# A change to a kernel

A Trainium2 kernel in raw Bass. Each change is traced through the code before it is run; then its result is given, and at the end why.

## The inputs

From the reference program:

~~~python
D_MODEL = 1024
BATCH = 1
SEQ = 512
DEPTH = 1
CHUNK = 64
Q_BLOCK = 128
GLA_HEADS = 4
GLA_DK = 128
GLA_DV = 256
GLA_RANK = 16
GLA_TAU = 16.0
GLA_QK = GLA_HEADS * GLA_DK
GLA_V = GLA_HEADS * GLA_DV
FOX_HEADS = 8
FOX_HD = 128
FOX_W = FOX_HEADS * FOX_HD
N_EXPERTS = 32
TOP_K = 4
D_FF = 1024
SWIGLU_LIMIT = 7.0
SWIGLU_ALPHA = 1.702
MOE_BLOCK = 128
LN_EPS = 1e-5
DEEPNORM_ALPHA = (2 * DEPTH) ** 0.25
DEEPNORM_BETA = (8 * DEPTH) ** -0.25
IN_SPLITS = (GLA_QK, GLA_QK, GLA_V, GLA_RANK, GLA_V, FOX_W, FOX_W, FOX_W, FOX_HEADS, D_MODEL, D_MODEL)
IN_COLS = sum(IN_SPLITS)
kernel_name = "gla_fox_gated_hybrid_moe_deepnorm"
_drawn_inputs = setup_inputs
def setup_inputs(seed: int = 0) -> dict:
    key = jax.random.key(seed)
    ks = jax.random.split(key, 24)
    L, D, E = DEPTH, D_MODEL, N_EXPERTS
    nrm = lambda k, shape: jax.random.normal(k, shape, jnp.float32)
    col_scale = np.ones((IN_COLS,), np.float32)
    off = 2 * GLA_QK
    col_scale[off:off + GLA_V] = DEEPNORM_BETA
    off = 2 * GLA_QK + GLA_V + GLA_RANK + GLA_V + 2 * FOX_W
    col_scale[off:off + FOX_W] = DEEPNORM_BETA
    w_in = nrm(ks[1], (L, D, IN_COLS)) * (D ** -0.5) * jnp.asarray(col_scale)
    return {
        "x": nrm(ks[0], (BATCH, SEQ, D)),
        "ln_in_g": 1.0 + 0.02 * nrm(ks[2], (D,)),
        "ln_in_b": 0.02 * nrm(ks[3], (D,)),
        "w_in": w_in,
        "w_gla_gate_up": nrm(ks[4], (L, GLA_RANK, GLA_QK)) * (GLA_RANK ** -0.5),
        "b_gla_gate": 1.0 + 0.5 * nrm(ks[5], (L, GLA_QK)),
        "g_gla_norm": 1.0 + 0.02 * nrm(ks[6], (L, GLA_DV)),
        "b_forget": 4.0 + 0.5 * nrm(ks[7], (L, FOX_HEADS)),
        "w_gla_proj": nrm(ks[8], (L, GLA_V, D)) * (GLA_V ** -0.5) * DEEPNORM_BETA,
        "w_fox_proj": nrm(ks[9], (L, FOX_W, D)) * (FOX_W ** -0.5) * DEEPNORM_BETA,
        "w_out": nrm(ks[10], (L, D, D)) * (D ** -0.5) * DEEPNORM_BETA,
        "ln_mix_g": 1.0 + 0.02 * nrm(ks[11], (L, D)),
        "ln_mix_b": 0.02 * nrm(ks[12], (L, D)),
        "w_router": nrm(ks[13], (L, D, E)) * (D ** -0.5),
        "b_router": 0.01 * nrm(ks[14], (L, E)),
        "w_gate_up": nrm(ks[15], (L, E, D, 2 * D_FF)) * (D ** -0.5) * DEEPNORM_BETA,
        "b_gate_up": 0.02 * nrm(ks[16], (L, E, 2 * D_FF)),
        "w_down": nrm(ks[17], (L, E, D_FF, D)) * (D_FF ** -0.5) * DEEPNORM_BETA,
        "b_down": 0.02 * nrm(ks[18], (L, E, D)),
        "ln_ffn_g": 1.0 + 0.02 * nrm(ks[19], (L, D)),
        "ln_ffn_b": 0.02 * nrm(ks[20], (L, D)),
    }
def setup_inputs(seed=0):
    import zlib
    import numpy as np
    out = dict(_drawn_inputs(seed))
    spreads = {}
    factors = {'w_gla_gate_up': 4.491,
     'g_gla_norm': 29.232,
     'b_forget': 57.112,
     'b_router': 6.92,
     'b_gate_up': 8.0,
     'b_down': 6.319,
     'ln_ffn_g': 8.042,
     'ln_ffn_b': 8.362,
     'w_fox_proj': 3.687}
    for name, (base, spread) in spreads.items():
        noise = np.random.default_rng([zlib.crc32(name.encode()), seed]).standard_normal(out[name].shape)
        drawn = base * np.exp(spread * noise) if base else spread * noise
        out[name] = __import__('jax').numpy.asarray(drawn.astype(out[name].dtype))
    for name, factor in factors.items():
        out[name] = (out[name] * factor).astype(out[name].dtype)
    return out
~~~

## The kernel

This version passes the check below. Parts that the changes do not touch are left out, as marked.

~~~python
import numpy as np
import concourse.bass as bass
from concourse import mybir
ALU = mybir.AluOpType
ACT = mybir.ActivationFunctionType
F32 = mybir.dt.float32
F32R = mybir.dt.float32r
BF16 = mybir.dt.bfloat16
I32 = mybir.dt.int32
U32 = mybir.dt.uint32
AX_X = mybir.AxisListType.X
P = 128
D = 1024
T = 512
TT = T // P
KT = D // P
# ... lines 17 to 22 left out
E = 32
# ... lines 24 to 29 left out
OVMAX = 16
# ... lines 31 to 42 left out
RAW, SPL = 4, 3
XRAW, XSPL = 6, 4
HK = KT // 2
# ... lines 46 to 57 left out
NCD = len(DENSE)
# ... lines 59 to 67 left out
GUC, DNC = KT, 4
STEPC = GUC + DNC
# ... lines 70 to 78 left out
        self.engine, self.sem, self.start, self.used = engine, sem, start, 0
# ... lines 80 to 88 left out
def build(nc, a, out):
    base = -(-nc.sbuf_base // 128) * 128
    def at(name, kb, shape, dtype=F32):
        return nc.alloc_sbuf_tensor_at(name, shape, dtype, offset=base + int(kb * 1024))
# ... lines 93 to 134 left out
    h2 = at("h2", 80, [P, TT, D])
    lnmix_g = at("lnmix_g", 160, [P, D])
    lnmix_b = at("lnmix_b", 164, [P, D])
    h2T = at("h2T", 128, [P, KT, T])
# ... lines 139 to 144 left out
    ovflag = at("ovflag", 106, [3 * E, 1])
# ... lines 146 to 164 left out
    bd = at("bd", 108, [P, D])
    row_t = at("row_t", 108, [P, D])
# ... lines 167 to 173 stand in the diff
    wlo2 = at("wlo2", 112, [P, CE], F32R)
    slots = at("slots", 124, [P, TT, P], F32R)
    slots1 = at("slots1", 126, [P, TT, P], F32R)
    xT1_hi = at("xT1_hi", 176, [P, KT, P], F32R)
    xT1_lo = at("xT1_lo", 120, [P, KT, P], F32R)
    pre = at("pre", 144, [P, 2, CE])
    xg = at("xg", 144, [P, D])
    xT_hi = at("xT_hi", 148, [P, KT, P], F32R)
    xT_lo = at("xT_lo", 152, [P, KT, P], F32R)
    gate_t = at("gate_t", 156, [P, FF])
    up_t = at("up_t", 160, [P, FF])
    act_t = at("act_t", 164, [P, FF])
    aT_hi = at("aT_hi", 168, [P, KT, P], F32R)
# ... lines 187 to 192 stand in the diff
    incl = at("incl", 193, [P, P])
    strict = at("strict", 193.5, [P, P])
# ... lines 195 to 198 left out
    w_rt = at("w_rt", 197.5, [P, KT, E])
    sm_raw = at("sm_raw", 198.5, [P, KT, RANK + FH])
    sm_hi = at("sm_hi", 199.25, [P, KT, RANK + FH], F32R)
    sm_lo = at("sm_lo", 200, [P, KT, RANK + FH], F32R)
# ... lines 203 to 233 left out
    queue = vec(4, 2)
# ... lines 235 to 241 left out
    psA = nc.alloc_psum_tensor("psA", [P, 4, 512], F32)
    psX = nc.alloc_psum_tensor("psX", [P, 4, 512], F32)
    psD, psT = psX[:, 0:2, :], psX[:, 2:4, :]
    h_dram = nc.dram_tensor("h_dram", [T, D], F32, kind="Internal").ap()
    h2_dram = nc.dram_tensor("h2_dram", [T, D], F32, kind="Internal").ap()
    list_dram = nc.dram_tensor("list_dram", [P * LE, 2], F32, kind="Internal").ap()
    acc_dram = nc.dram_tensor("acc_dram", [T, D], F32, kind="Internal").ap()
    bgu_dram = nc.dram_tensor("bgu_dram", [2, E * 2 * FF], F32R, kind="Internal").ap()
    bgu_rows = bgu_dram.rearrange("s (e c) -> s e c", e=E)
    S = nc.alloc_semaphore
# ... lines 252 to 259 left out
    bias_out = S("bias_out")
    h_norm, h_turned, hT_hi_s, hT_lo_s, h_out, h_back = (
# ... lines 262 to 270 stand in the diff
    ds_done, st_ready, go_done, otok_ready, go_turned, gla_out = (
        S("ds_done"), S("st_ready"), S("go_done"), S("otok_ready"), S("go_turned"), S("gla_out"))
# ... lines 273 to 281 left out
    pre_in = [S(f"pre_in{n}") for n in range(2)]
# ... lines 283 to 292 stand in the diff
    bd_in, gt_done, gT_ready = S("bd_in"), S("gt_done"), S("gT_ready")
# ... lines 294 to 299 left out
    gu_done, up_ev = S("gu_done"), S("up_ev")
    gate_min, silu_done, act_ready = S("gate_min"), S("silu_done"), S("act_ready")
    aturn_done, aT_hi_s, aT_lo_s = S("aturn_done"), S("aT_hi_s"), S("aT_lo_s")
# ... lines 303 to 308 stand in the diff
    none_left, match_seq = S("none_left"), S("match_seq")
# ... lines 310 to 318 left out
    def bcast(vector, n=D):
# ... lines 320 to 338 left out
    def tile_no(i, c):
        return STEPC * (i - 1) + GUC + c
    def down_used(i):
# ... lines 342 to 347 stand in the diff
        ss = c % XSPL
        return (whi[:, ss, :], wlo[:, ss, :]) if ss < SPL else (whi2[:], wlo2[:])
# ... lines 350 to 357 left out
    def logits_at(t):
        return psA[:, 2, 0:E] if t == TT - 1 else psX[:, 1, t * E:(t + 1) * E]
# ... lines 360 to 362 left out
    def _(sp):
        def load_x(t):
            sp.dma_start(xt[:, t, :], x_tiles[t]).then_inc(x_in[t], 16)
        def load_params():
# ... lines 367 to 378 left out
            sp.dma_start(bias_raw[:], a["b_gate_up"][0].rearrange("e (q c) -> (e q) c", c=512)).then_inc(bias_in, 16)
# ... lines 380 to 439 left out
        sp.wait_ge(y_out, 16 * (E - 2))
        finish(0)
        sp.wait_ge(routed, 1)
# ... lines 443 to 456 left out
    def _(pool):
# ... lines 458 to 541 left out
        def gather(tables, turned):
# ... lines 543 to 548 left out
            pool.sem_inc(gathers, 1)
            g.indirect_dma_start(xg[:], None, h2_dram, bass.IndirectOffsetOnAxis(ap=gidx[:, 0:1], axis=0),
                                 bounds_check=token_bound, oob_is_err=False).then_inc(xg_in, 16)
        def scatter(i):
            pool.wait_ge(y_ready, i + 1)
            if isinstance(i, int) and i == 0:
                pool.wait_ge(acc_out, 16 * TT)
            else:
                pool.wait_ge(y_out, 16 * i)
            pool.sem_inc(scatters, 1)
            g.indirect_dma_start(acc_dram, bass.IndirectOffsetOnAxis(ap=didx[:, 0:1], axis=0), y_t[:], None,
                                 bounds_check=token_bound, oob_is_err=False, compute_op=ALU.add).then_inc(y_out, 16)
# ... lines 561 to 566 stand in the diff
            g.dma_start(bd[32 * r:32 * (r + 1), :], a["b_down"][0]).then_inc(bd_in, 16)
        for t in range(TT):
# ... lines 569 to 572 left out
        pool.wait_ge(gu_done, 1)
        load_bgu(1)
        gather(3, 2)
        list_tile(2)
        list_tile(3)
# ... lines 578 to 584 stand in the diff
            pool.wait_ge(ridx_ready, 1)
            pool.wait_ge(stage_ready, TT + t + 1)
            pool.wait_ge(y_out, 16 * (i - 1))
            g.indirect_dma_start(acc_dram, bass.IndirectOffsetOnAxis(ap=ridx[:, t:t + 1], axis=0), h2[:, t, :], None,
                                 bounds_check=token_bound, oob_is_err=False, compute_op=ALU.add).then_inc(bias_added, 16)
# ... lines 590 to 602 stand in the diff
            body(i, False)
        body(E - 2, False)
        pool.wait_ge(y_out, 16 * (E - 2))
# ... lines 606 to 620 left out
        with pool.If(count > 0):
# ... lines 622 to 624 left out
            pool.wait_ge(y_out, 16 * (E - 1))
            pool.sem_inc(scatters, 1)
            g.indirect_dma_start(acc_dram, bass.IndirectOffsetOnAxis(ap=ridx[:, 1:2], axis=0), y_t[:], None,
                                 bounds_check=token_bound, oob_is_err=False).then_inc(y_out, 16)
            with pool.Fori(0, count) as j:
                e = pool.value_load(ovtab[0:1, bass.ds(j, 1)], min_val=0, max_val=E - 1)
                gather(E + 4 + j, E + j)
                load_bgu(e)
# ... lines 633 to 637 left out
        pool.sem_inc(scatters, 1)
# ... lines 639 to 641 left out
    def _(act):
        s_ = nc.scalar
# ... lines 644 to 646 left out
        def dense_hi(c):
# ... lines 648 to 650 left out
            s_.copy(whi[:, c % SPL, :], raw[:, c % RAW, :]).then_inc(hi_ready, 1)
# ... lines 652 to 660 left out
        def x_root(t):
# ... lines 662 to 664 left out
            s_.activation(rstd[:, t:t + 1], asq[:, t:t + 1], ACT.Sqrt, bias=eps_c, scale=1.0 / D).then_inc(std_ready, 1)
        def h_hi(t):
            act.wait_ge(h_turned, t + 2)
            ps = psX[:, 2 * (t % 2):2 * (t % 2) + 2, :].rearrange("p b (k c) -> p (b k) c", k=4)
            s_.copy(hT_hi[:, :, t * P:(t + 1) * P], ps).then_inc(hT_hi_s, 1)
# ... lines 670 to 673 left out
        def row_stats(n, row, chain):
# ... lines 675 to 678 left out
            s_.activation(lstd[:, n:n + 1], lsum[:, 2 * n + 1:2 * n + 2], ACT.Sqrt, bias=eps_f,
                          scale=1.0 / D).then_inc(std_ready, 1)
        def final_stats(t, loaded, chain):
# ... lines 682 to 686 left out
            s_.activation(rstd[:, t:t + 1], asq[:, t:t + 1], ACT.Sqrt, bias=eps_f, scale=1.0 / D).then_inc(std_ready, 1)
# ... lines 688 to 694 left out
        s_.copy(lnin_g[:], psA[:, 0:2, :].rearrange("p b c -> p (b c)")).then_inc(lnin_ready, 1)
        h_hi_half(1)
        dense_hi(1)
        s_.copy(lnin_b[:], psA[:, 2:4, :].rearrange("p b c -> p (b c)")).then_inc(lnin_ready, 1)
# ... lines 699 to 707 left out
        s_.copy(sm_hi[:], sm_raw[:]).then_inc(small_hi, 1)
        act.wait_ge(bias_in, 16)
        s_.copy(bias_hi[:], bias_raw[:]).then_inc(small_hi, 1)
        def evacuate(c, half):
# ... lines 712 to 716 left out
            if kind in BY_TOKEN:
                if kind == "gv" and half == 0:
                    act.wait_ge(h_out, 16 * TT)
                for t in (2 * half, 2 * half + 1):
                    src = psA[:, t, :]
                    pair = j // 2
                    if kind == "fv":
                        ins = s_.copy(fv[:, 4 * pair:4 * pair + 4, t, :], src.rearrange("p (h c) -> p h c", h=4))
                    else:
                        ins = s_.copy({"gk": gk, "gv": gv}[kind][:, t, 512 * pair:512 * (pair + 1)], src)
                    if t % 2 == 0:
                        ins.then_inc(act_half, 1)
            else:
                i = 2 * j + half
                src = psA[:, bank, :]
# ... lines 732 to 737 left out
                elif kind == "fk":
                    ins = s_.copy(fqk[j % 2][:, 1, half, :], src)
# ... lines 740 to 744 left out
        def log_sigmoid_tail(dst, src):
            seq.link(s_.activation(dst, src, ACT.Abs))
            seq.link(s_.activation(dst, dst, ACT.Exp, scale=-1.0))
# ... lines 748 to 763 stand in the diff
                s_.copy(la_hi[:], la[:]).then_inc(la_ready, 1)
            if s in (8, 9):
# ... lines 766 to 774 left out
            if s == 11:
                act.wait_ge(tot_done, 2)
                s_.copy(decay.rearrange("p h (t j) -> p (h t) j", j=2),
# ... lines 778 to 792 left out
            if s == FSLOT:
                act.wait_ge(f_done, 1)
                s_.copy(fcum, psX[:, 0, 0:TT * FH].rearrange("p (t h) -> p t h", t=TT)).then_inc(f_evac, 1)
# ... lines 796 to 799 left out
            if 2 <= q < ATT_SLOTS + 2:
                for b, (h, t) in enumerate(attention_tiles(q - 2)):
                    act.wait_ge(at_out, 2 * (q - 2) + b + 1)
                    s_.copy(foxT[:, h, t * P:(t + 1) * P], psX[:, 2 + b, 0:P]).then_inc(at_evac, 1)
# ... lines 804 to 809 left out
            if 1 <= q < ATT_SLOTS + 1:
                for b, (h, t) in enumerate(attention_tiles(q - 1)):
                    act.wait_ge(at_turn, 2 * (q - 1) + b + 1)
                    n = P * (t + 1)
                    s_.copy(probsT[:, b, 0:n], psX[:, 2 + b, 0:n]).then_inc(at_probT, 1)
            if GRS0 <= s < GRS0 + 4:
# ... lines 816 to 819 left out
                s_.copy(gr_hi[:, pair, :], gr[:, pair, :]).then_inc(gr_hi_s, 1)
# ... lines 821 to 828 left out
        for u in range(4):
            pair = slice(2 * u, 2 * u + 2)
            s_.copy(hT_hi[:, pair, :], foxT[:, pair, :]).then_inc(fox_hi, 1)
        for c in range(NPROJ + 2, NCD):
            dense_hi(c)
        def mix_high(i):
            act.wait_ge(dve_half, 2 * (NCD - NPROJ) - KT + i + 1)
            s_.copy(mix_hi[:, i, :], mix[:, i, :]).then_inc(mix_hi_s, 1)
        for i in range(4):
            mix_high(i)
        for j in range(4):
            raw_wait(act, NCD + j)
            act.wait_ge(half_done, 2 * (NCD - SPL + j // 2 + 1))
            s_.copy(wo_high(j), raw[:, (NCD + j) % RAW, :]).then_inc(wo_hi_s, 1)
# ... lines 843 to 847 left out
        def tile_hi(slot, uses, n, c):
# ... lines 849 to 851 left out
            else:
                act.wait_ge(tile_used, n - XSPL + 1)
            s_.copy(xsplit(c)[0], xraw(slot)).then_inc(hi_ready, 1)
        def pre_hi(n):
# ... lines 856 to 860 left out
            s_.copy(xsplit(n)[0], pre[:, n, :]).then_inc(hi_ready, 1)
        def step_hi(i, c):
            tile_hi(tile_slot(c), tile_uses(i, c), tile_no(i, c), c)
        def h2_turned_out(t):
            for half in range(2):
                act.wait_ge(h2_turned, 2 * t + half + 1)
                ps = psX[:, 2 + half, :].rearrange("p (k c) -> p k c", k=4)
                s_.copy(h2T[:, 4 * half:4 * half + 4, t * P:(t + 1) * P], ps).then_inc(h2T_evac, 1)
        def logits_out(t):
# ... lines 870 to 872 left out
            s_.copy(logitsT[:], psX[:, 0, 0:P]).then_inc(lg_out, 1)
# ... lines 874 to 895 left out
        def turned_hi(done, count, dst, sem):
            act.wait_ge(done, count)
            ps = psT.rearrange("p b (k c) -> p (b k) c", k=4)
            s_.copy(dst[:], ps).then_inc(sem, 1)
# ... lines 900 to 905 stand in the diff
            s_.activation(y_t[:], psD.rearrange("p b c -> p (b c)"), ACT.Copy,
                          scale=queue[:, 0, 1:2]).then_inc(y_ready, 1)
        def y_evac(i, free, src=psD):
            act.wait_ge(tile_used, down_used(i))
# ... lines 910 to 914 left out
        s_.copy(xT_hi[:], psA[:, 0:2, :].rearrange("p b (k c) -> p (b k) c", k=4)).then_inc(xT_hi_s, 1)
# ... lines 916 to 918 left out
        s_.copy(gT[:], psX[:, 2, 0:P]).then_inc(gT_ready, 1)
        step_hi(1, 0)
        turned_hi(xt_done, 2, xT1_hi, xT_hi_s)
# ... lines 922 to 927 left out
        for c in range(XSPL + 3, STEPC):
# ... lines 929 to 934 stand in the diff
        turned_hi(aturn_done, 2, aT_hi, aT_hi_s)
# ... lines 936 to 940 left out
        def body(i):
            second = isinstance(i, int) and i == 2
            for c in range(XSPL, STEPC):
# ... lines 944 to 947 left out
                if second and c == 9:
# ... lines 949 to 954 stand in the diff
            turned_hi(aturn_done, i + 1, aT_hi, aT_hi_s)
# ... lines 956 to 958 left out
        for c in range(XSPL, STEPC):
# ... lines 960 to 966 left out
        turned_hi(aturn_done, E, xT_hi, aT_hi_s)
# ... lines 968 to 975 left out
        act.wait_ge(tile_used, down_used(E - 1))
        row_stats(1, psA[:, 0:2, :].rearrange("p b c -> p (b c)"), fin)
        act.wait_ge(last_ready, 2)
        act.wait_ge(y_out, 16 * (E - 1))
        s_.copy(y_t[:], psA[:, 0:2, :].rearrange("p b c -> p (b c)")).then_inc(y_ready, 1)
        act.wait_ge(routed, 1)
        count = act.value_load(ovtab[0:1, 2 * OVMAX:2 * OVMAX + 1], min_val=0, max_val=OVMAX)
        with act.If(count > 0):
            with act.Fori(0, count) as j:
                turned_hi(xt_done, E + 1 + j, xT_hi, xT_hi_s)
                for c in range(GUC):
                    tile_hi(c % XRAW, NMAIN // XRAW + BODY_USES * j + c // XRAW + 1, NMAIN + STEPC * j + c, c)
                silu(E + j)
                for c in range(GUC, STEPC):
                    tile_hi(c % XRAW, NMAIN // XRAW + BODY_USES * j + c // XRAW + 1, NMAIN + STEPC * j + c, c)
# ... lines 991 to 995 left out
    def _(dve):
# ... lines 997 to 1011 left out
        def h_lo(t):
            dve.wait_ge(hT_hi_s, t + 2)
            ps = psX[:, 2 * (t % 2):2 * (t % 2) + 2, :].rearrange("p b (k c) -> p (b k) c", k=4)
            cols = slice(t * P, (t + 1) * P)
            v.tensor_tensor(hT_lo[:, :, cols], ps, hT_hi[:, :, cols].bitcast(F32), ALU.subtract).then_inc(hT_lo_s, 1)
# ... lines 1017 to 1019 left out
        def first_apply():
# ... lines 1021 to 1023 left out
            for half in range(2):
                row = xt[:, 0, 512 * half:512 * (half + 1)]
                seq.link(v.scalar_tensor_tensor(row, row, mv[:, 0, 0:1], psA[:, half, :], ALU.subtract, ALU.mult))
                v.scalar_tensor_tensor(row, row, rstd[:, 0:1], psA[:, 2 + half, :], ALU.mult, ALU.add).then_inc(h_norm, 1)
# ... lines 1028 to 1066 left out
        def hook(s):
            if s == 5:
                dve.wait_ge(la_ln, 1)
                v.scalar_tensor_tensor(la[:], psX[:], 0.0, la[:], ALU.min, ALU.subtract).then_inc(la_ready, 1)
            if s == 6:
                dve.wait_ge(la_ready, 2)
                v.tensor_tensor(la_lo[:], la[:], la_hi[:].bitcast(F32), ALU.subtract).then_inc(la_ready, 1)
# ... lines 1074 to 1079 left out
            if s == 10:
                dve.wait_ge(fl_evac, 1)
# ... lines 1082 to 1184 left out
        def pre_lo(n):
            dve.wait_ge(hi_ready, NCD + n + 1)
            hi, lo = xsplit(n)
            v.tensor_tensor(lo, pre[:, n, :], hi.bitcast(F32), ALU.subtract).then_inc(lo_ready, 1)
# ... lines 1189 to 1194 left out
        def mix_half(t, half):
            cols = slice(512 * half, 512 * (half + 1))
# ... lines 1197 to 1201 left out
        def mix_norm(t):
# ... lines 1203 to 1208 left out
            for half in range(2):
                cols = slice(512 * half, 512 * (half + 1))
# ... lines 1211 to 1219 left out
        def choose(t):
# ... lines 1221 to 1230 left out
            v.tensor_reduce(member[:, t, :], hot[:, t].rearrange("p k e -> p e k"), AX_X, ALU.add).then_inc(mem_ready, 1)
            dve.wait_ge(mem_ready, t + 1)
# ... lines 1233 to 1244 left out
        def place(t):
            seq.join()
            dve.wait_ge(pos_done, t + 1)
            seq.link(v.tensor_tensor(posm[:, t, 0:E], posb[:, t, :], psX[:, 1, P + t * E:P + (t + 1) * E], ALU.add))
            v.tensor_scalar(slots[:, t, :], iota[:, 0:P], posm[:, t, 0:1], None, ALU.is_equal).then_inc(placed, 1)
# ... lines 1250 to 1258 left out
        def tile_lo(slot, n, c):
            dve.wait_ge(hi_ready, NCD + n + 1)
            hi, lo = xsplit(c)
            v.tensor_tensor(lo, xraw(slot), hi.bitcast(F32), ALU.subtract).then_inc(lo_ready, 1)
# ... lines 1263 to 1287 left out
        slot_rows(slice(1, 2), iota[:, 0:P], slots1)
# ... lines 1289 to 1292 left out
        v.tensor_tensor(xT_lo[:], psA[:, 0:2, :].rearrange("p b (k c) -> p (b k) c", k=4), xT_hi[:].bitcast(F32),
# ... lines 1294 to 1299 left out
        v.tensor_copy(gate_s[:], gate_s[:]).then_inc(vals_ready, 1)
# ... lines 1301 to 1305 left out
        def take_table(x, chain):
            dve.wait_ge(tab_done, x + 1)
            chain.mark(v.tensor_reduce(queue[:, 3, 1:2], psD[:, 0, 2:4], AX_X, ALU.add))
            if isinstance(x, int) and x <= 1:
# ... lines 1310 to 1313 left out
            dve.wait_ge(xg_in, 16 * (x - 1))
# ... lines 1315 to 1317 left out
        def turned_lo(hi_sem, count, hi, lo, sem):
            dve.wait_ge(hi_sem, count)
            ps = psT.rearrange("p b (k c) -> p (b k) c", k=4)
            v.tensor_tensor(lo[:], ps, hi[:].bitcast(F32), ALU.subtract).then_inc(sem, 1)
# ... lines 1322 to 1328 stand in the diff
                            -LIMIT, ALU.min, ALU.max).then_inc(up_ev, 1)
        def swiglu_out(i):
            dve.wait_ge(silu_done, i + 1)
            dve.wait_ge(up_ev, i + 1)
# ... lines 1333 to 1336 left out
        slot_rows(slice(2, 3), iota[:, 0:P], slots)
# ... lines 1338 to 1343 left out
        ins.then_inc(counts_in, 1)
        step_lo(1, 0)
        turned_lo(xT_hi_s, 2, xT1_hi, xT1_lo, xT_lo_s)
        shift_queue(seq)
        step_lo(1, 1)
        swiglu_in(0)
# ... lines 1350 to 1357 left out
        def body(i, chain):
            first = isinstance(i, int) and i == 1
            if first:
                slot_rows(bass.ds(i + 2, 1), iota[:, 0:P], slots)
            step_lo(i, XSPL)
            if first:
                turned_lo(aT_hi_s, 1, aT_hi, aT_lo, aT_lo_s)
# ... lines 1365 to 1377 stand in the diff
                                    ALU.mult).then_inc(ovhot_ready, 1)
            if not first:
                dve.wait_ge(y_out, 16 * (i - 1))
                chain.mark(v.tensor_copy(didx[:], lrows[:, bass.ds(i - 1, 1)]))
                chain.mark(v.tensor_copy(queue[:, 0, 1:2], ltab[:, bass.ds(i - 1, 1), 1]))
                dve.wait_ge(xg_in, 16 * (i + 1))
                chain.join()
                v.tensor_copy(gidx[:], lrows[:, bass.ds(i + 2, 1)]).then_inc(tab_ready, 1)
# ... lines 1386 to 1392 stand in the diff
            swiglu_in(i)
            turned_lo(xT_hi_s, i + 2, xT_hi, xT_lo, xT_lo_s)
# ... lines 1395 to 1415 left out
        dve.wait_ge(y_out, 16 * (E - 2))
# ... lines 1417 to 1420 left out
        step_lo(E - 1, STEPC - 3)
# ... lines 1422 to 1427 left out
        step_lo(E - 1, STEPC - 2)
# ... lines 1429 to 1436 left out
        def final_norm(base, fin):
            for t in range(TT):
# ... lines 1439 to 1441 left out
                fin.link(v.scalar_tensor_tensor(row, row, anmean[:, t:t + 1], lnffn_g[:], ALU.add, ALU.mult))
                v.scalar_tensor_tensor(row, row, rstd[:, t:t + 1], lnffn_b[:], ALU.mult, ALU.add).then_inc(fin_ready, 1)
        def row_norm(n, src, row, fin):
            dve.wait_ge(std_ready, 3 * TT + n + 1)
            fin.link(v.reciprocal(lstd[:, n:n + 1], lstd[:, n:n + 1]))
            fin.link(v.scalar_tensor_tensor(row, src, lmean[:, n:n + 1], lnffn_g[:], ALU.add, ALU.mult))
# ... lines 1448 to 1455 left out
        row_norm(1, psA[:, 0:2, :].rearrange("p b c -> p (b c)"), up_t[:], fin)
        start = seq.used
        count = dve.value_load(ovtab[0:1, 2 * OVMAX:2 * OVMAX + 1], min_val=0, max_val=OVMAX)
        with dve.If(count > 0):
            with dve.Fori(0, count) as j:
                chain = Steps(dve, dve_seq, start + (DVE_OV_LINKS + 1) * j)
                e = dve.value_load(ovtab[0:1, bass.ds(j, 1)], min_val=0, max_val=E - 1)
                first = dve.value_load(ovtab[0:1, bass.ds(j + OVMAX, 1)], min_val=P, max_val=3 * P)
                dve.wait_ge(y_out, 16 * (E + j))
                slot_rows(bass.ds(e, 1), iota[:, bass.ds(first, P)], slots)
# ... lines 1466 to 1469 left out
                v.tensor_scalar(gidx[:], psD[:, 0, 0:1], BIG, None, ALU.add).then_inc(tab_ready, 1)
# ... lines 1471 to 1477 stand in the diff
                turned_lo(aT_hi_s, E + 1 + j, aT_hi, aT_lo, aT_lo_s)
                dve.wait_ge(y_out, 16 * (E + j + 1))
                ov_used = chain.used
            dve.sem_inc(over_done, 1)
# ... lines 1482 to 1484 left out
    def _(pe):
        mm = nc.tensor.matmul
        def passes(dst, stat, mov, first, last):
            (sh, sl), (mh, ml) = stat, mov
            mm(dst, sh, mh, start=first, stop=False)
            mm(dst, sh, ml, start=False, stop=False)
            return mm(dst, sl, mh, start=False, stop=last)
        def turn(dst, src, done):
            for k in range(KT):
# ... lines 1494 to 1502 left out
        for b in range(4):
            row = slice(32 * b, 32 * b + 1)
            ins = mm(psA[:, b, :], ones[row, :], ln_rows[row, :], start=True, stop=True)
# ... lines 1506 to 1537 left out
        def chunk_half(c, half):
# ... lines 1539 to 1553 left out
            hiv = whi[:, ss, :].rearrange("p (k c) -> p k c", k=KT)
            lov = wlo[:, ss, :].rearrange("p (k c) -> p k c", k=KT)
# ... lines 1556 to 1560 left out
            else:
                dst = psA[:, bank, :]
                col = slice(half * P, (half + 1) * P)
                for k in range(KT):
                    ins = passes(dst, (hiv[:, k, col], lov[:, k, col]), (moving[0][:, k, :], moving[1][:, k, :]),
                                 k == 0, k == KT - 1)
            ins.then_inc(half_done, 1)
        def hook(s):
            if s == 3:
                pe.wait_ge(small_hi, 1)
                pe.wait_ge(small_lo, 1)
# ... lines 1572 to 1592 stand in the diff
                    mm(psX[:, t, :], suffix[:], la_hi[:, t, :], start=True, stop=False)
                    mm(psX[:, t, :], suffix[:], la_lo[:, t, :], start=False, stop=True).then_inc(suf_done, 1)
# ... lines 1595 to 1604 left out
            if GLA0 <= s < GLA0 + 3 * GH:
                h, part = divmod(s - GLA0, 3)
                if part == 0:
# ... lines 1608 to 1613 left out
                    for n in range(NCH):
                        rows = slice(CHUNK * (n % 2), CHUNK * (n % 2 + 1))
# ... lines 1616 to 1619 left out
                if part == 1:
                    pe.wait_ge(st_ready, h + 1)
                    for n in range(NCH):
                        rows = slice(CHUNK * (n % 2), CHUNK * (n % 2 + 1))
# ... lines 1624 to 1719 left out
        def turn_h2(t, half):
# ... lines 1721 to 1723 left out
            for k in range(4):
                cols = slice((4 * half + k) * P, (4 * half + k + 1) * P)
# ... lines 1726 to 1737 left out
        def turn_logits(t):
# ... lines 1739 to 1741 left out
            elif t >= 1:
                pe.wait_ge(mem_ready, t)
            if 1 <= t < TT - 1:
                pe.wait_ge(placed, t)
# ... lines 1746 to 1748 left out
        def positions(t):
            pe.wait_ge(mem_ready, t + 1)
# ... lines 1751 to 1753 left out
            mm(dst, strict[:], member[:, t, :], start=t == 0, stop=True).then_inc(pos_done, 1)
        def pick(t):
            pe.wait_ge(placed, t + 1)
            if t == 0:
                pe.wait_ge(wo_evac, 2 * (TT - 1))
            for k in range(KT):
                ins = mm(psA[:, k // 4, (k % 4) * P:(k % 4 + 1) * P], h2[:, t, k * P:(k + 1) * P],
                         slots[:, t, :].bitcast(F32), start=t == 0 and k % 4 == 0, stop=t == TT - 1 and k % 4 == 3,
                         skip_group_check=True)
# ... lines 1763 to 1766 left out
        for t in range(TT):
            if t >= 2:
                pe.wait_ge(wo_evac, 2 * (t - 1))
            for j in range(4):
                hi = wo_high(j).rearrange("p (k c) -> p k c", k=HK)
                lo = raw_lo[:, (NCD + j) % RAW, :].rearrange("p (k c) -> p k c", k=HK)
# ... lines 1773 to 1810 left out
        def table(x, e):
            if isinstance(x, int) and x == 0:
                pe.wait_ge(vals_ready, 1)
# ... lines 1814 to 1816 left out
            src = slots1 if isinstance(x, int) and x == 1 else slots
# ... lines 1818 to 1820 left out
        def overflow_counts():
# ... lines 1822 to 1840 stand in the diff
            for b in range(4):
                if after_first and b == 2:
                    pe.wait_ge(up_ev, 1)
                cols = slice(b * 512, (b + 1) * 512)
                ins = passes(psA[:, b, :], (parts[0][:, c, :], parts[1][:, c, :]), (hi[:, cols], lo[:, cols]), c == 0,
                             False)
            ins.then_inc(tile_used, 1)
        def first_tile():
            tile_ready(0)
            hi, lo = xsplit(0)
            pe.wait_ge(xT_hi_s, 1)
            for b in (2, 3, 0, 1):
                if b == 0:
                    pe.wait_ge(xT_lo_s, 1)
                cols = slice(b * 512, (b + 1) * 512)
                mm(psA[:, b, :], xT_hi[:, 0, :], hi[:, cols], start=True, stop=False)
                mm(psA[:, b, :], xT_hi[:, 0, :], lo[:, cols], start=False, stop=False)
            for b in range(4):
                ins = mm(psA[:, b, :], xT_lo[:, 0, :], hi[:, b * 512:(b + 1) * 512], start=False, stop=False)
            ins.then_inc(tile_used, 1)
        def gate_up_bias(i):
            pe.wait_ge(bgu_in, 32 * (i + 1))
            for b in range(4):
                rows = slice(32 * b, 32 * b + 2)
                ins = mm(psA[:, b, :], ones_r[rows, :], bgu[rows, :], start=False, stop=True)
            ins.then_inc(gu_done, 1)
        def down(n, c, q, dst=psD, parts=(aT_hi, aT_lo), opened=False):
            tile_ready(n)
            hi, lo = xsplit(c)
            for kk in range(2):
                k = 2 * q + kk
                for b in range(2):
                    cols = slice(kk * D + b * 512, kk * D + (b + 1) * 512)
                    ins = passes(dst[:, b, :], (parts[0][:, k, :], parts[1][:, k, :]), (hi[:, cols], lo[:, cols]),
                                 k == 0 and not opened, k == KT - 1)
            ins.then_inc(tile_used, 1)
        def gate_bias(half):
            for t in range(TT):
                rows = slice(E * t, E * (t + 1))
                mm(psX[:, t, :], gT[rows, :], bd[rows, 512 * half:512 * (half + 1)], start=True,
                   stop=True).then_inc(stage_done, 1)
        def turn_x(x):
            pe.wait_ge(xg_in, 16 * x)
# ... lines 1884 to 1892 left out
        for c in range(1, GUC):
            gate_up(c, c, (xT_hi, xT_lo))
# ... lines 1895 to 1904 left out
        gate_up_bias(0)
        pe.wait_ge(tab_ready, 2)
        table(2, 2)
        def body(i):
            first = isinstance(i, int) and i == 1
            second = isinstance(i, int) and i == 2
            split_ready(xT_hi_s, xT_lo_s, i + 1)
# ... lines 1912 to 1920 stand in the diff
                    if c == 4:
# ... lines 1922 to 1924 left out
                if c == GUC - 2:
                    if first:
# ... lines 1927 to 1934 left out
                    gate_bias(0)
# ... lines 1936 to 1942 stand in the diff
            turn_x(i + 1)
            if first:
                pe.wait_ge(tab_ready, i + 3)
                pe.wait_ge(routed, 1)
            else:
                pe.wait_ge(y_ready, i - 1)
            for q in range(DNC):
                down(tile_no(i, GUC + q), GUC + q, q)
            turn_a(i, i + 1)
        body(1)
        body(2)
# ... lines 1954 to 1967 stand in the diff
                pe.wait_ge(match_seq, 3)
                turn_a(E - 1, E - 1)
            down(tile_no(E - 1, GUC + q), GUC + q, q)
        def add_rows(stat, rows, first):
            for b in range(2):
                mm(psA[:, b, :], stat[:], rows[:, b * 512:(b + 1) * 512], start=first, stop=False)
        pe.wait_ge(up_ev, E)
# ... lines 1975 to 1977 left out
        for q in range(DNC):
            down(tile_no(E, q), q, q, psA[:, 0:2, :], (xT_hi, xT_lo), True)
# ... lines 1980 to 1983 left out
        with pe.If(count > 0):
            with pe.Fori(0, count) as j:
# ... lines 1986 to 1988 left out
                turn_x(E + j)
# ... lines 1990 to 1996 stand in the diff
                    down(NMAIN + STEPC * j + GUC + q, GUC + q, q)
    block.__exit__(None, None, None)
_INS = ['x', 'ln_in_g', 'ln_in_b', 'w_in', 'w_gla_gate_up', 'b_gla_gate', 'g_gla_norm', 'b_forget', 'w_gla_proj',
        'w_fox_proj', 'w_out', 'ln_mix_g', 'ln_mix_b', 'w_router', 'b_router', 'w_gate_up', 'b_gate_up', 'w_down',
        'b_down', 'ln_ffn_g', 'ln_ffn_b']
def kernel(**inputs):
# ... lines 2003 to 2011 left out
    out = nc.dram_tensor("out_h", (1, T, D), F32, kind="ExternalOutput").ap()
# ... lines 2013 to 2015 left out
~~~

## The check

Each version is built for the chip and then run in the instruction-level simulator with its race detector on. The run must end, and the outputs must be finite and agree with the reference within bounds. A version can fail by a data race, a semaphore race, a deadlock, NaN or inf, wrong values, a read of memory that it has not written, or a refusal by the build. The simulator fills memory that was never written with NaN and refuses most reads of bytes that still belong to an earlier tile. The race detector takes semaphore waits and drains, with what follows from them, as order. Queue order serves between TensorE's matmuls and transposes, except in the row-tile case below; on another engine it does not order a compute instruction's write after an earlier compute instruction's read, whatever the distance. It also counts as data races, when nothing orders them, two engines on one PSUM bank and 32-partition quadrant, reads included; two matmuls from different row tiles of one tiling mode into one bank and quadrant; and two Pool instructions in which different Q7 cores both read or both write the same 16 partitions, the cores being counted from each operand's start partition. A wait on an engine's compute instruction covers its earlier compute instructions. Most reads of SBUF or PSUM bytes last written under another tensor's name are refused, padding included.

## Change 1, to the kernel above

~~~diff
--- before.py
+++ after.py
@@ -167,7 +167,7 @@
     ridx = at("ridx", 191.78125, [P, TT], U32)
     match = at("match", 104, [P, P])
     tokens = at("tokens", 104.5, [P, P])
-    lnffn_g = at("lnffn_g", 120, [P, D])
+    lnffn_g = at("lnffn_g", 203, [P, D])
     lnffn_b = at("lnffn_b", 172, [P, D])
     raw2 = at("raw2", 128, [P, XRAW - RAW, CE])
     whi2 = at("whi2", 96, [P, CE], F32R)
@@ -187,6 +187,8 @@
     y_t = at("y_t", 176, [P, D])
     bgu = at("bgu", 180, [P, 512], F32R)
     aT_lo = at("aT_lo", 184, [P, KT, P], F32R)
+    bias_row = at("bias_row", 182, [P, 512])
+    bias_all = at("bias_all", 120, [P, 4, 512])
     acc = at("acc", 80, [P, TT, D])
     ident = at("ident", 192, [P, P])
     suffix = at("suffix", 192.5, [P, P], F32R)
@@ -262,9 +264,9 @@
         S("h_norm"), S("h_turned"), S("hT_hi_s"), S("hT_lo_s"), S("h_out"), S("h_back"))
     half_done = S("half_done")
     act_half, dve_half = S("act_half"), S("dve_half")
-    small_done, smT_evac = S("small_done"), S("smT_evac")
-    fl_done, fl_evac = S("fl_done"), S("fl_evac")
-    gate_pre, la_ln, la_ready = S("gate_pre"), S("la_ln"), S("la_ready")
+    smT_evac = S("smT_evac")
+    fl_evac = S("fl_evac")
+    low_product, la_ln, la_ready = S("low_product"), S("la_ln"), S("la_ready")
     suf_done, kd_exp, kd_mul = S("suf_done"), S("kd_exp"), S("kd_mul")
     tot_done, dec_ready, lsf_ln, lsf_ready = S("tot_done"), S("dec_ready"), S("lsf_ln"), S("lsf_ready")
     lsf_in = S("lsf_in")
@@ -283,10 +285,9 @@
     early_done, early_ready = S("early_done"), S("early_ready")
     blank_ready, list_blank, list_rows, list_out, ltab_in = (
         S("blank_ready"), S("list_blank"), S("list_rows"), S("list_out"), S("ltab_in"))
-    counts_in, placed, vals_ready, counts_done = S("counts_in"), S("placed"), S("vals_ready"), S("counts_done")
-    mem_ready, pos_done, flag_ready, pre_done, ovhot_ready, ovlist_done, routed = (
-        S("mem_ready"), S("pos_done"), S("flag_ready"), S("pre_done"), S("ovhot_ready"),
-        S("ovlist_done"), S("routed"))
+    counts_in, placed, vals_ready, ov_product = S("counts_in"), S("placed"), S("vals_ready"), S("ov_product")
+    mem_ready, pos_done, flag_ready, ovhot_ready, routed = (
+        S("mem_ready"), S("pos_done"), S("flag_ready"), S("ovhot_ready"), S("routed"))
     slot_ready, tab_done, tab_ready = S("slot_ready"), S("tab_done"), S("tab_ready")
     xg_in, xt_done, xT_hi_s, xT_lo_s = S("xg_in"), S("xt_done"), S("xT_hi_s"), S("xT_lo_s")
     tile_used = S("tile_used")
@@ -303,6 +304,7 @@
     y_ready, y_out = S("y_ready"), S("y_out")
     gathers, scatters = S("gathers"), S("scatters")
     bgu_in = S("bgu_in")
+    brow_in, bias_spread, seeded = S("brow_in"), S("bias_spread"), S("seeded")
     acc_in = [S(f"acc_in{t}") for t in range(TT)]
     acc_out, last_in, last_ready, last_out = S("acc_out"), S("last_in"), S("last_ready"), S("last_out")
     fin_ready, fin_out, over_done = S("fin_ready"), S("fin_out"), S("over_done")
@@ -342,6 +344,8 @@
         if not isinstance(i, int):
             return STEPC * i + 2 * GUC + DNC
         return STEPC * i + 2 * GUC + DNC if i < E - 1 else NMAIN
+    def gu_used(i):
+        return STEPC * i + DNC
     def xraw(slot):
         return raw[:, slot, :] if slot < RAW else raw2[:, slot - RAW, :]
     def xsplit(c):
@@ -561,6 +565,17 @@
         def load_bgu(e):
             for part in range(2):
                 g.dma_start(bgu[part:P:32, :], bgu_rows[part, e, :].rearrange("(n c) -> n c", c=512)).then_inc(bgu_in, 16)
+        def load_row(e):
+            pool.wait_ge(bias_spread, 4 * (e - 2))
+            g.dma_start(bias_row[0:P:32, :], a["b_gate_up"][0][e].rearrange("(n c) -> n c", c=512)).then_inc(brow_in, 16)
+        def spread_row(e):
+            pool.wait_ge(brow_in, 16 * (e - 1))
+            if isinstance(e, int) and e == 2:
+                pool.wait_ge(gu_done, 2)
+            else:
+                pool.wait_ge(seeded, e - 2)
+            for n in range(4):
+                g.partition_broadcast(bias_all[:, n, :], bias_row[32 * n:32 * n + 1, :]).then_inc(bias_spread, 1)
         load_bgu(0)
         gather(None, None)
         for r in range(TT):
@@ -578,7 +593,8 @@
         pool.wait_ge(list_out, 16 * TT * TOPK)
         g.dma_start(ltab[:], list_dram.rearrange("(p e) c -> p e c", p=P)).then_inc(ltab_in, 16)
         pool.wait_ge(routed, 1)
-        pool.wait_ge(gu_done, 2)
+        g.dma_start(bias_row[0:P:32, :], a["b_gate_up"][0][2].rearrange("(n c) -> n c", c=512)).then_inc(brow_in, 16)
+        spread_row(2)
         g.dma_start(lnffn_g[:], bcast(a["ln_ffn_g"][0])).then_inc(lnffn_in, 16)
         g.dma_start(lnffn_b[:], bcast(a["ln_ffn_b"][0])).then_inc(lnffn_in, 16)
         def add_bias(t, i):
@@ -590,13 +606,14 @@
             pool.wait_ge(bias_added, 16 * (t + 1))
         def body(i, last):
             if not last:
-                pool.wait_ge(gu_done, i + 1)
-                load_bgu(i + 1)
                 if not isinstance(i, int) or i < E - 2:
+                    load_row(i + 2)
                     gather(i + 3, i + 2)
             if isinstance(i, int) and 3 <= i < 3 + TT:
                 add_bias(i - 3, i)
             scatter(i - 1)
+            if not last and (not isinstance(i, int) or i < E - 2):
+                spread_row(i + 2)
         for i in range(1, 3 + TT):
             body(i, False)
         with pool.Fori(3 + TT, E - 2) as i:
@@ -748,16 +765,16 @@
             return s_.activation(dst, dst, ACT.Ln, bias=1.0)
         def hook(s):
             if s == 3:
-                act.wait_ge(small_done, 1)
+                act.wait_ge(low_product, 1)
                 for r in range(TT):
                     rows = slice(32 * r, 32 * r + RANK + FH)
                     ins = s_.copy(smT[rows, :], psX[0:RANK + FH, 2, r * P:(r + 1) * P])
                 ins.then_inc(smT_evac, 1)
             if s == 4:
-                act.wait_ge(fl_done, 1)
+                act.wait_ge(low_product, 2)
                 s_.copy(fl[:], psX[:, :, 0:FH]).then_inc(fl_evac, 1)
             if s == 5:
-                act.wait_ge(gate_pre, 1)
+                act.wait_ge(low_product, 3)
                 log_sigmoid_tail(la[:], psX[:]).then_inc(la_ln, 1)
             if s == 6:
                 act.wait_ge(la_ready, 1)
@@ -900,6 +917,10 @@
         def silu(i):
             act.wait_ge(gate_min, i + 1)
             s_.activation(act_t[:], gate_t[:], ACT.Silu, scale=SLOPE).then_inc(silu_done, 1)
+        def seed(e):
+            act.wait_ge(up_ev, e)
+            act.wait_ge(bias_spread, 4 * (e - 1))
+            s_.copy(psA[:], bias_all[:]).then_inc(seeded, 1)
         def y_evac_over(j, free):
             act.wait_ge(tile_used, NMAIN + STEPC * j + STEPC)
             act.wait_ge(tab_ready, free)
@@ -929,6 +950,7 @@
             step_hi(1, c)
         turned_hi(xt_done, 3, xT_hi, xT_hi_s)
         silu(1)
+        seed(2)
         for c in range(XSPL):
             step_hi(2, c)
         y_evac(0, 4)
@@ -949,6 +971,7 @@
                     stage(1)
             turned_hi(xt_done, i + 2, xT_hi, xT_hi_s)
             silu(i)
+            seed(i + 1)
             for c in range(XSPL):
                 step_hi(i + 1, c)
             y_evac(i - 1, i + 3)
@@ -1322,7 +1345,15 @@
         def by_pair(tile):
             return tile.rearrange("t (q k p) -> t q k p", p=P, k=2)
         def swiglu_in(i):
-            dve.wait_ge(gu_done, i + 1)
+            if isinstance(i, int) and i < 2:
+                dve.wait_ge(gu_done, i + 1)
+            else:
+                dve.wait_ge(tile_used, gu_used(i))
+            clip(i)
+        def swiglu_in_over(j):
+            dve.wait_ge(gu_done, 3 + j)
+            clip(E + j)
+        def clip(i):
             v.tensor_scalar(by_pair(gate_t), psA[:, 0:2, :].rearrange("t b (q p k) -> t (b q) k p", p=P, k=2), LIMIT,
                             None, ALU.min).then_inc(gate_min, 1)
             v.tensor_scalar(by_pair(up_t), psA[:, 2:4, :].rearrange("t b (q p k) -> t (b q) k p", p=P, k=2), LIMIT,
@@ -1365,13 +1396,13 @@
             for c in range(XSPL + 1, XSPL + 5):
                 step_lo(i, c)
                 if first and c == XSPL + 2:
-                    dve.wait_ge(counts_done, 1)
+                    dve.wait_ge(ov_product, 1)
                     v.tensor_scalar(ovflag[:], psX[0:3 * E, 1, 0:1], ovbase[0:3 * E], None,
                                     ALU.is_gt).then_inc(flag_ready, 1)
                     dve.wait_ge(flag_ready, 1)
                     v.tensor_copy(ovpre[:], ovflag[:]).then_inc(flag_ready, 1)
                 if first and c == XSPL + 3:
-                    dve.wait_ge(pre_done, 1)
+                    dve.wait_ge(ov_product, 2)
                     v.tensor_copy(ovpre[:], psX[0:3 * E, 1, 1:2]).then_inc(ovhot_ready, 1)
                     dve.wait_ge(ovhot_ready, 1)
                     v.tensor_scalar(ovhot[:], iota[0:3 * E, 0:OVMAX], ovpre[:], ovflag[:], ALU.is_equal,
@@ -1386,7 +1417,7 @@
             else:
                 shift_queue(chain)
                 take_table(i + 2, chain)
-                dve.wait_ge(ovlist_done, 1)
+                dve.wait_ge(ov_product, 3)
                 v.tensor_copy(ovtab[:], psX[0:1, 1, 4:4 + 2 * OVMAX + 1]).then_inc(routed, 1)
             for c in range(XSPL + 5, STEPC):
                 step_lo(i, c)
@@ -1471,7 +1502,7 @@
                 turned_lo(xT_hi_s, E + 1 + j, xT_hi, xT_lo, xT_lo_s)
                 for c in range(GUC):
                     tile_lo(c % XRAW, NMAIN + STEPC * j + c, c)
-                swiglu_in(E + j)
+                swiglu_in_over(j)
                 swiglu_out(E + j)
                 for c in range(GUC, STEPC):
                     tile_lo(c % XRAW, NMAIN + STEPC * j + c, c)
@@ -1572,21 +1603,21 @@
                 for k in range(KT):
                     ins = passes(psX[0:RANK + FH, 2, :], (sm_hi[:, k, :], sm_lo[:, k, :]),
                                  (hT_hi[:, k, :], hT_lo[:, k, :]), k == 0, k == KT - 1)
-                ins.then_inc(small_done, 1)
+                ins.then_inc(low_product, 1)
             if s == 4:
                 pe.wait_ge(smT_evac, 1)
                 for t in range(TT):
                     rows = slice(32 * t, 32 * t + RANK + FH)
                     ins = mm(psX[:, t, 0:FH], smT[rows, :], ident[rows, 32 * t + RANK:32 * t + RANK + FH],
                              start=True, stop=True)
-                ins.then_inc(fl_done, 1)
+                ins.then_inc(low_product, 1)
             if s == 5:
                 pe.wait_ge(fl_evac, 1)
                 pe.wait_ge(params_in, 192)
                 for t in range(TT):
                     rows = slice(32 * t, 32 * (t + 1))
                     ins = mm(psX[:, t, :], smT[rows, :], w_up[rows, :], start=True, stop=True)
-                ins.then_inc(gate_pre, 1)
+                ins.then_inc(low_product, 1)
             if s in (8, 9):
                 pe.wait_ge(la_ready, 3)
                 for t in (2 * (s - 8), 2 * (s - 8) + 1):
@@ -1822,19 +1853,29 @@
             pe.wait_ge(counts_in, 1)
             for t in range(TT):
                 ins = mm(psX[0:3 * E, 1, 0:1], member3[:, t, :], ones[:, 0:1], start=t == 0, stop=t == TT - 1)
-            ins.then_inc(counts_done, 1)
+            ins.then_inc(ov_product, 1)
         def overflow_ranks():
             pe.wait_ge(flag_ready, 2)
-            mm(psX[0:3 * E, 1, 1:2], strict[0:3 * E, 0:3 * E], ovflag[:], start=True, stop=True).then_inc(pre_done, 1)
+            mm(psX[0:3 * E, 1, 1:2], strict[0:3 * E, 0:3 * E], ovflag[:], start=True, stop=True).then_inc(ov_product, 1)
         def overflow_list():
             pe.wait_ge(ovhot_ready, 2)
             mm(psX[0:1, 1, 4:4 + OVMAX], ovexp[0:3 * E], ovhot[:], start=True, stop=True)
             mm(psX[0:1, 1, 4 + OVMAX:4 + 2 * OVMAX], ovbase[0:3 * E], ovhot[:], start=True, stop=True)
             mm(psX[0:1, 1, 4 + 2 * OVMAX:5 + 2 * OVMAX], ovflag[:], ones[0:3 * E, 0:1], start=True,
-               stop=True).then_inc(ovlist_done, 1)
+               stop=True).then_inc(ov_product, 1)
         def tile_ready(n):
             pe.wait_ge(hi_ready, NCD + n + 1)
             pe.wait_ge(lo_ready, NCD + n + 1)
+        def gate_up_seeded(n, c):
+            tile_ready(n)
+            hi, lo = xsplit(c)
+            for b in range(4):
+                cols = slice(b * 512, (b + 1) * 512)
+                mm(psA[:, b, :], xT_hi[:, c, :], hi[:, cols], start=False, stop=False, skip_group_check=True)
+                mm(psA[:, b, :], xT_hi[:, c, :], lo[:, cols], start=False, stop=False, skip_group_check=True)
+                ins = mm(psA[:, b, :], xT_lo[:, c, :], hi[:, cols], start=False, stop=c == KT - 1,
+                         skip_group_check=True)
+            ins.then_inc(tile_used, 1)
         def gate_up(n, c, parts, after_first=False):
             tile_ready(n)
             hi, lo = xsplit(c)
@@ -1912,9 +1953,12 @@
             if first:
                 pe.wait_ge(gate_min, 1)
             else:
-                pe.wait_ge(up_ev, i)
+                pe.wait_ge(seeded, i - 1)
             for c in range(GUC):
-                gate_up(tile_no(i, c), c, (xT1_hi, xT1_lo) if first else (xT_hi, xT_lo), first and c == 0)
+                if first:
+                    gate_up(tile_no(i, c), c, (xT1_hi, xT1_lo), c == 0)
+                else:
+                    gate_up_seeded(tile_no(i, c), c)
                 if first:
                     if c == 2:
                         turn_a(0, 1)
@@ -1936,7 +1980,8 @@
                 if second and c == 5:
                     pe.wait_ge(stage_ready, TT)
                     gate_bias(1)
-            gate_up_bias(i)
+            if first:
+                gate_up_bias(i)
             if second:
                 pe.wait_ge(stage_ready, 2 * TT)
             split_ready(aT_hi_s, aT_lo_s, i)
@@ -1954,14 +1999,13 @@
         with pe.Fori(3, E - 1) as i:
             body(i)
         split_ready(xT_hi_s, xT_lo_s, E)
-        pe.wait_ge(up_ev, E - 1)
+        pe.wait_ge(seeded, E - 2)
         for c in range(GUC):
-            gate_up(tile_no(E - 1, c), c, (xT_hi, xT_lo))
+            gate_up_seeded(tile_no(E - 1, c), c)
             if c == 2:
                 split_ready(aT_hi_s, aT_lo_s, E - 1)
                 pe.wait_ge(match_seq, 1)
                 mm(psT[:, 0, 0:P], ones[:], tokens[:], start=True, stop=True).then_inc(match_seq, 1)
-        gate_up_bias(E - 1)
         pe.wait_ge(y_ready, E - 2)
         for q in range(DNC):
             if q == DNC - 1:
@@ -1990,7 +2034,7 @@
                 split_ready(xT_hi_s, xT_lo_s, E + 1 + j)
                 for c in range(GUC):
                     gate_up(NMAIN + STEPC * j + c, c, (xT_hi, xT_lo))
-                gate_up_bias(E + j)
+                gate_up_bias(2 + j)
                 turn_a(E + j, E + j)
                 split_ready(aT_hi_s, aT_lo_s, E + 1 + j)
                 for q in range(DNC):
~~~

### Trace

1. Hunks in order.
 - `lnffn_g` moves from 120 to 203.
 - New `bias_row` at 182 and `bias_all` at 120.
 - `small_done`, `fl_done` and `gate_pre` become `low_product`. `counts_done`, `pre_done` and `ovlist_done` become `ov_product`.
 - New semaphores `brow_in`, `bias_spread`, `seeded`, and helper `gu_used`.
 - Pool gains `load_row` and `spread_row`, and loses the per-step `load_bgu` with its `gu_done` wait.
 - ACT gains `seed`, which writes `psA`.
 - DVE's `swiglu_in` waits on `tile_used` from step 2, and `swiglu_in_over` is new.
 - PE gains `gate_up_seeded` with `start=False`, drops `gate_up_bias` for steps 2 to 31, and renumbers the overflow bias to `2 + j`.

2. Addresses. `bias_row` is 512*4 = 2 KiB, 182 to 184; `bgu` ends at 182 and `aT_lo` begins at 184. `bias_all` is 4*512*4 = 8 KiB, 120 to 128. `lnffn_g` spans 203 to 207 KiB, ending at base + 211968 bytes. With 224 KiB = 229376 bytes active, 17408 bytes remain for base and scratch, so a 16 KiB scratch leaves 1024. The value of `nc.sbuf_base` is not printed. The printed neighbour `sm_lo` is 8*24*4 = 768 bytes and ends at 200.75. Lines 203 to 233 are left out, so tenants there cannot be checked.

3. Who else uses 120 to 128? Of the allocations printed here, `xT1_lo` has 120 to 124, `slots` 124 to 126, `slots1` 126 to 128. The first write is `spread_row(2)`, after `routed` 1 and `gu_done` 2. `gu_done` 2 follows the step 1 matmuls that read `xT1_lo`. `routed` is set by DVE after `take_table(3)`, whose `tab_done` covers the last main-path table product on `slots`. Earlier tables on `slots1` precede it on PE. Overflow writes `slots` after `y_out` 16*(E+j), long after seed(31) read `bias_all`, and writes before it reads. Closed.

4. Merged counters. `low_product` is raised by PE at s = 3, 4, 5 and ACT waits 1, 2, 3. `ov_product` is raised by counts, ranks, list and DVE waits 1, 2, 3. One engine raises each, and its matmuls complete in program order. No ambiguous wait arises.

5. Bias loading. The row for expert 2 gives `brow_in` 16; `spread_row(2)` waits 16*(2-1) = 16 and raises `bias_spread` to 4. Pool body(1) runs `load_row(3)`, waiting 4, then `spread_row(3)`, waiting `brow_in` 32 and `seeded` 1. At body(10), `load_row(12)` waits 40 = 4*10, satisfied by rows 2 to 11. Last, body(29) handles row 31: `brow_in` 480, `seeded` 29. Body(30) does neither. Only one row DMA is in flight, because the next load waits for the previous broadcast. So `brow_in` cannot be met by mixed increments.

6. Could `spread_row(e)` overwrite `bias_all` before ACT has read it? Seed(2) makes `seeded` 1 and seed(e-1) makes it e-2. The wait is `seeded, e - 2`. Closed for e from 3; for e = 2 there is no earlier reader.

7. `partition_broadcast` reads partitions 0, 32, 64, 96 of `bias_row`. The DMA writes `bias_row[0:P:32, :]`, exactly those, and all are SBUF, legal for Pool. The four broadcasts each read through the core counted from the operand start, on different partition groups, and write 128 partitions with the same core mapping, to different bytes. Between calls, `bias_spread`, seed and `seeded` give order. Whether the instruction needs a source at partition 0 the Trainium skill does not say, and no other call is printed; this remains a small build or value risk.

8. Seeded accumulation. The Trainium skill's PSUM page says ScalarE writes neither set nor clear the written bits, and a matmul without `first_mm` adds only where a bit is set; its warning is that any non-zero seed depends on those bits. Which matmul last cleared `psA`? Step 1's `gate_up` with `c == 0` starts each bank over all 512 columns and 128 partitions, which sets every bit again. From then to step 31, `turn_x`, `turn_a`, `down`, `gate_bias` and the tables write `psX`. The printed writers of `psA` all use `start=False`. So at step 2 each bit is set and the seed is kept, likewise at step 15 and step 31. Overflow uses the ordinary `gate_up` with a start. The suspicion of an overwritten seed ends there.

9. `psA` bank conflicts. `seed(e)` waits `up_ev` e. `up_ev` is raised by the second clip of step e-1, which covers the gate clip before it. That clip waited for PE's last gate/up matmul. PE's next write waits `seeded, i - 1`: for i = 2, 1 from seed(2); for step 31, `E - 2` = 30 from seed(31). ACT, DVE and PE thus take turns on all four banks.

10. `tile_used` arithmetic. Step 0 gives 8. Body(1) gives 8+12 = 20. Body(2) gate/up reaches 28 = 12*2+4, the value of `gu_used(2)`. Step 15 needs 184 = 8+12*14+8. Step 31 needs 376 = 8+12*30+8. The increment sits on bank 3's last matmul, so every bank is complete.

11. `gu_done` now reaches 2, then 3+j in overflow, matching `swiglu_in_over`. `gate_up_bias(2+j)` needs `bgu_in` 32*(3+j): two main loads plus j+1 overflow loads. `bgu` is refilled for overflow after the step 1 read is covered by `gu_done` 2; for j of 1 or more, `gather` precedes `load_bgu`, and DVE's `tab_ready` follows `y_out` of the previous entry. Other `gu_done` waits, beside Pool's printed `pool.wait_ge(gu_done, 1)` before `load_bgu(1)`, could only stand in left-out lines.

12. Deadlock test. Seed(2) stands after `silu(1)` and needs Pool's first spread. That needs `routed` and `gu_done` 2, both fed by step 1 tiles that ACT issued earlier. In general seed(i+1), in ACT body(i), needs Pool body(i-1), which waits on `scatter(i-2)` and so on `y_evac(i-2)` in ACT body(i-1). It also needs `seeded` i-1, from ACT body(i-1). `gather(i+2, i+1)` depends on DVE and PE bodies i-1. At i = 4, `add_bias(0)` in Pool body(3) needs `stage_ready` from step 2. All edges point backward, so the suspected cycle does not close.

13. Values. The seed is the fp32 bias in the same "(n c)" order that the hi/lo rows used, added before clipping, and each row index equals its expert.

14. Forecast: no fault is shown. The riskiest new access is ACT's non-zero seed in `psA`, closed by step 1's full-bank starts and `pe.wait_ge(seeded, i - 1)`. What remains open is the unseen tenants near 203 and 182 KiB and the broadcast's operand rules.

Verdict before the run: it passes the check (chance of passing: 73 in 100).

### Result

The version failed with a data race.

~~~text
RaceCondition: Serialization hazard (Pool instruction with Q7 core 2 reading SBUF partitions 32-47 then Pool instruction with Q7 core 0 reading SBUF partitions 32-47): the earlier instruction completes at semaphore $197 >= 48 and engine Pool has only waited for $197 >= 32 when the current instruction issues; two Q7 cores both reading, or both writing, the same 16 SBUF partitions at the same time can corrupt data and hang the Pool engine (seen on trn2 hardware). Make the Pool engine wait for the earlier instruction's completion before it issues the current one.
Earlier instruction:
I-785 :  PL DMACopy out=[dt.float32@xg_137_set:[[1024, 128], [1, 1024]]] in=[dt.float32@h2_dram_set:[[1024, 512], [1, 1024]], dt.uint32@gidx_169_set:[[1, 128], [1, 1]], R[Pool_val_511_722]] queue=qPoolDynamic mode=Copy oob_is_err=False cce_op=AluOpType.bypass single_packet=False ant_dge_precooked=False  update:S[xg_in]+=16
Current instruction:
I-793 :  PL PartitionBroadcast out=[dt.float32@bias_all_148_set+512:[[2048, 128], [1, 512]]] in=[dt.float32@bias_row_147_set+16384:[[512, 1], [1, 512]]] isa_opcode=240 verify=True op_name=PartitionBroadcast _channels=128  update:S[bias_spread]++1
~~~

## Trying a fix

I-785 is the gather of Pool `body(1)`: `gather(4, 3)` raises `xg_in` from 32 to 48, and a Q7 core 2 reads `gidx` on partitions 32-47. I-793 is `spread_row(3)` with n = 1: its source `bias_row[32:33, :]` starts at partition 32, so core 0, counted from there, reads the same partitions. Pool has only `xg_in` 32 behind it. The change's `spread_row(i + 2)` set this off. Sources at 64 and 96 clash likewise, and so does the offset read of `didx` by `scatter(i - 1)`, which completes at `y_out` 16*i. The repair must supply both completions before the broadcasts: `xg_in` 16*(i+2) and `y_out` 16*i. `add_bias` already waits for `bias_added`. In the other direction `load_row` waits for `bias_spread` before the next gather. One place before `spread_row` serves all bodies.

~~~diff
--- before.py
+++ after.py
@@ -614,4 +614,6 @@
             scatter(i - 1)
             if not last and (not isinstance(i, int) or i < E - 2):
+                pool.wait_ge(xg_in, 16 * (i + 2))
+                pool.wait_ge(y_out, 16 * i)
                 spread_row(i + 2)
         for i in range(1, 3 + TT):
~~~

At i = 1 the waits are 48 and 16, at i = 29 they are 496 and 464, exactly the gather and scatter just issued. Both finish without anything later from Pool, so no cycle arises: `seed(i + 2)` stands after `y_evac(i - 1)` in ACT. After the last spread, `scatter(29)` is behind `y_ready` 30 and so behind `seed(31)`. Risks that the first fault may have hidden are the non-zero seed in `psA` and unseen tenants near 203 KiB. Chance of passing: 73 in 100.

The patched version passed the check.

The run confirms that `xg_in` 16*(i+2) and `y_out` 16*i before `spread_row(i + 2)` remove the report; it was made in the simulator, not on a chip. The patch cures the fault. No run had the `xg_in` wait without the `y_out` wait, so the need for the latter rests on the code. Given up is the overlap of the broadcasts with the gather and scatter just issued. The same waits inside `spread_row` would also serve.

## Why change 1 failed

The deciding rule is the check's rule on Pool instructions, repeated in the message: two Q7 cores, each counted from its operand's start partition, must not both read the same 16 partitions without a completion wait. Queue order on Pool does not supply one.

Before the change the printed Pool `body` held no compute instruction starting at another partition. Its indirect DMAs read `gidx`, `didx` and `ridx` from partition 0, so each group of partitions had one and the same core. The hazard is real on trn2: by the message, it can corrupt data and hang the Pool engine there.

The trace in hindsight. Step 7 went wrong. It says "The four broadcasts each read through the core counted from the operand start, on different partition groups" and compares the broadcasts only with one another. It never applied the same core count to Pool's neighbouring instructions.

The printed `body` shows `gather(i + 3, i + 2)` and `scatter(i - 1)` before `spread_row(i + 2)`, and `spread_row` has no wait on `xg_in` or `y_out`. With the check's rule on Q7 cores, that was enough to find the fault.

Step 5 followed only `brow_in`, `bias_spread` and `seeded`, and step 12 tested edges for deadlock, not for missing completion waits. By the code the unfinished scatter is a second pair of the same kind; no run reported it, and the patched version waits for it. The operand risk left open in step 7 did not occur: the build accepted the instruction, and the patched version's values passed. The non-zero seed of steps 8 and 14 held as well. Step 14's "no fault is shown" fell with step 7.

To carry over. When a change adds a Pool compute instruction, count the Q7 cores from each operand's start partition. Compare it with the Pool gathers, scatters and compute instructions before and after it. Where different cores both read, or both write, the same 16 partitions, Pool must have the earlier instruction's completion behind it, by a wait or an explicit drain or by what follows from one, before it issues the later.
